# A change to a kernel

A Trainium2 kernel in Tile. Each change is traced through the code before it is run; then its result is given, and at the end why.

## The inputs

From the reference program:

~~~python
D_MODEL = 1024
BATCH = 1
SEQ = 512
DEPTH = 2
CHUNK = 64
N_EVEN = (DEPTH + 1) // 2
N_ODD = DEPTH // 2
EPS = 1e-6
POOL_WINDOWS = (2, 4, 8, 16)
POOL_GROUP = D_MODEL // 8
POOL_WIDTH = POOL_GROUP * len(POOL_WINDOWS)
SC_WIDTH = D_MODEL // 2
SC_GROUPS = 8
CONV_WIDTH = 3
AB_IN = POOL_WIDTH + 3 * SC_WIDTH
AB_OUT = POOL_WIDTH + SC_WIDTH
GLA_HEADS = 4
GLA_DK = D_MODEL // 2
GLA_DV = D_MODEL
GLA_HK = GLA_DK // GLA_HEADS
GLA_HV = GLA_DV // GLA_HEADS
GLA_RANK = 16
GLA_TAU = 16.0
GLA_IN = 2 * GLA_DK + 2 * GLA_DV + GLA_RANK
D_FF = 2816
kernel_name = "hybrid_pool_shortconv_gla_convffn"
_drawn_inputs = setup_inputs
def setup_inputs(seed: int = 0) -> dict:
    key = jax.random.key(seed)
    ks = jax.random.split(key, 24)
    nrm = jax.random.normal
    f = jnp.float32
    return {
        "x": nrm(ks[0], (BATCH, SEQ, D_MODEL), f),
        "mix_norm": 1.0 + 0.02 * nrm(ks[1], (DEPTH, D_MODEL), f),
        "ffn_norm": 1.0 + 0.02 * nrm(ks[2], (DEPTH, D_MODEL), f),
        "ab_w_in": nrm(ks[3], (N_EVEN, D_MODEL, AB_IN), f) * D_MODEL ** -0.5,
        "pool_w": nrm(ks[4], (N_EVEN, len(POOL_WINDOWS), POOL_GROUP, POOL_GROUP), f) * POOL_GROUP ** -0.5,
        "pool_b": 0.02 * nrm(ks[5], (N_EVEN, POOL_WIDTH), f),
        "pool_scale": 1.0 + 0.02 * nrm(ks[6], (N_EVEN, POOL_WIDTH), f),
        "sc_conv_w": nrm(ks[7], (N_EVEN, CONV_WIDTH, SC_WIDTH), f) * CONV_WIDTH ** -0.5,
        "sc_conv_b": 0.02 * nrm(ks[8], (N_EVEN, SC_WIDTH), f),
        "ab_w_out": nrm(ks[9], (N_EVEN, AB_OUT, D_MODEL), f) * AB_OUT ** -0.5,
        "gla_w_in": nrm(ks[10], (N_ODD, D_MODEL, GLA_IN), f) * D_MODEL ** -0.5,
        "gla_w_g2": nrm(ks[11], (N_ODD, GLA_RANK, GLA_DK), f) * GLA_RANK ** -0.5,
        "gla_b_g": 0.1 * nrm(ks[12], (N_ODD, GLA_DK), f),
        "gla_norm": 1.0 + 0.02 * nrm(ks[13], (N_ODD, GLA_HV), f),
        "gla_w_out": nrm(ks[14], (N_ODD, GLA_DV, D_MODEL), f) * GLA_DV ** -0.5,
        "ffn_w_up": nrm(ks[15], (DEPTH, D_MODEL, 2 * D_FF), f) * D_MODEL ** -0.5,
        "ffn_conv_w": nrm(ks[16], (DEPTH, CONV_WIDTH, D_FF), f) * CONV_WIDTH ** -0.5,
        "ffn_conv_b": 0.02 * nrm(ks[17], (DEPTH, D_FF), f),
        "ffn_w_down": nrm(ks[18], (DEPTH, D_FF, D_MODEL), f) * D_FF ** -0.5,
        "final_norm": 1.0 + 0.02 * nrm(ks[19], (D_MODEL,), f),
    }
def setup_inputs(seed=0):
    import zlib
    import numpy as np
    out = dict(_drawn_inputs(seed))
    spreads = {}
    factors = {'ffn_norm': 2.883,
     'pool_b': 3.753,
     'pool_scale': 4.369,
     'sc_conv_b': 4.108,
     'gla_b_g': 3.266,
     'gla_norm': 6.956,
     'ffn_conv_b': 4.32,
     'final_norm': 2.848}
    for name, (base, spread) in spreads.items():
        noise = np.random.default_rng([zlib.crc32(name.encode()), seed]).standard_normal(out[name].shape)
        drawn = base * np.exp(spread * noise) if base else spread * noise
        out[name] = __import__('jax').numpy.asarray(drawn.astype(out[name].dtype))
    for name, factor in factors.items():
        out[name] = (out[name] * factor).astype(out[name].dtype)
    return out
~~~

## The kernel

This version passes the check below. Parts that the changes do not touch are left out, as marked.

~~~python
from contextlib import ExitStack
import concourse.bass as bass
import concourse.tile as tile
from concourse import mybir
from concourse._compat import with_exitstack
F32 = mybir.dt.float32
F32R = mybir.dt.float32r
I32 = mybir.dt.int32
RSQRT_BITS = float(0x5F3759DF)
AF = mybir.ActivationFunctionType
ALU = mybir.AluOpType
P = 128
T = 512
D = 1024
KD = D // P
DFF = 2816
NF = DFF // P
WINDOWS = (2, 4, 8, 16)
CHUNK = 64
NCH = T // CHUNK
NTT = T // P
HEADS = 4
EPS = 1e-6
VG = 1040
RANK = 16
STACK = 96
VG_COLS = (272, 256, 256, 256)
VG_K = ((3, 3, 2), (4, 4), (4, 4), (4, 4))
WBLK = 1024
# ... lines 30 to 36 stand in the diff
HK = KD // 2
QUARTER = HK * P
TILE_ORDER = (0, 4, 1, 5, 2, 6, 3, 7)
UNIT = 1.364
MM = 0.2272
PAIR = 7 * UNIT
PLAIN = 8 * UNIT
NORM = 0.46
PE_AT = {"p1": 0, "p2": 1, "p6": 3, "p5": 5, "p7": 6, "p4": 9, "p3": 11}
LEFT = {
    "p1": ("a1", 0), "p2": ("a1", 1), "p6": ("s2", 0), "p5": ("s31p", 1), "p7": ("s31p", 0), "p4": ("a2", 1),
    "p3": ("a2", 0),
}
# ... lines 50 to 63 stand in the diff
for _name, _w in (
    ("mix0", 8), ("mix1", 8), ("ffn0", 8), ("ffn1", 8), ("fin", 8),
    ("pool_b", 4), ("pool_scale", 4), ("sc_w", 12), ("sc_b", 4),
    ("b_g", 4), ("gnorm", 2),
    ("fw0", 66), ("fw1", 66), ("fb0", 22), ("fb1", 22),
):
    COLS[_name] = _n
    _n += _w
NCOLS = _n
@with_exitstack
def trunk_kernel(ctx, tc, xT, cols, w_first, w_lead, w_ab, w_pool, w_abo, w_vg, w_qk, w_r, w_g2, w_go, w_up, w_dn, w_ds, w_de, out):
    nc = tc.nc
    V, S, G, PE = nc.vector, nc.scalar, nc.gpsimd, nc.tensor
    cp = ctx.enter_context(tc.tile_pool(name="cp", bufs=1))
    big = ctx.enter_context(tc.tile_pool(name="big", bufs=NBIG))
    wp = ctx.enter_context(tc.tile_pool(name="wp", bufs=3))
    wsp = ctx.enter_context(tc.tile_pool(name="wsp", bufs=4))
    hp = ctx.enter_context(tc.tile_pool(name="hp", bufs=2))
    sp = ctx.enter_context(tc.tile_pool(name="sp", bufs=2))
    ps = ctx.enter_context(tc.tile_pool(name="ps", bufs=8, space=bass.MemoryType.PSUM))
    def slot(dt=F32, name="s"):
        return big.tile([P, T], dt, tag="s", name=name)
    stage = {}
    def open_stage(name, bufs=NSIDE):
# ... lines 88 to 90 left out
        stage[name] = stage["stack"].enter_context(tc.tile_pool(name=name, bufs=bufs))
    def side(dt=F32, name="s"):
        return stage["side"].tile([P, T], dt, tag="s", name=name)
    open_stage("side")
    def half(name):
        return hp.tile([P, H], F32, tag="h", name=name)
    def bank(name="ps"):
        return ps.tile([P, T], F32, tag="ps", name=name)
# ... lines 99 to 109 left out
    def lead_load(k0, k1):
        raw = wp.tile([P, WBLK], F32, tag="raw", name="raw_lead")[:, : (k1 - k0) * T]
        src = w_lead[k0 - 1 : k1 - 1].rearrange("k p n -> p k n")
        nc.sync.dma_start(raw.rearrange("p (k n) -> p k n", n=T), src)
        lead.append((raw, k0, k1))
    def x_load(k):
        nc.sync.dma_start(x[k], xT[k * P : (k + 1) * P, :])
    first = wp.tile([P, WBLK], F32, tag="raw", name="raw_lead")[:, : T + KD]
# ... lines 118 to 151 left out
    G.memset(ident, 1.0)
    G.affine_select(ident, ident, [[-1, P]], ALU.is_equal, 0.0, base=0, channel_multiplier=1)
    inv = cp.tile([P, 16], F32, tag="inv", name="inv")
    for t in range(16):
        G.memset(inv[:, t : t + 1], 1.0 / (t + 1))
    def f32(ap):
        return ap.bitcast(F32)
    def split(hi, lo, src):
        S.activation(hi, src, AF.Copy)
        V.tensor_tensor(lo, src, f32(hi), ALU.subtract)
    def down_blocks():
        yield from ((j, k0, kt) for k0, kt in zip(DOWN_AT, DOWN_K) for j in range(4))
        yield from ((j, k0, kt) for j in range(4, KD) for k0, kt in zip(DOWN_AT, DOWN_K))
    def weight_order():
# ... lines 166 to 170 left out
        for l in range(2):
            for j, k0, kt in down_blocks():
                yield w_dn[l, j, :, k0 * P : (k0 + kt) * P], kt, P, SKEW * (l == 1 and j == KD - 1)
            if l == 0:
                off = 0
                for n, ks in zip(VG_COLS, VG_K):
                    for kt in ks:
# ... lines 178 to 186 left out
    def fetch_steps():
        src, kt, n, *skew = next(order)
# ... lines 189 to 191 left out
        raw = wp.tile([P, WBLK], F32, tag="raw", name="raw")[:, :m]
        loads.append(nc.sync.dma_start(raw, src).ins)
        parts = []
        def high():
            parts.append(wsp.tile([P, WPITCH], F32R, tag="hi", name="hi")[:, h0 : h0 + m])
            S.activation(parts[0], raw, AF.Copy)
        def low():
            parts.append(wsp.tile([P, WPITCH], F32R, tag="lo", name="lo")[:, h0 : h0 + m])
            V.tensor_tensor(parts[1], raw, f32(parts[0]), ALU.subtract)
            ready.append([t.rearrange("p (k n) -> p k n", k=kt) for t in parts])
        return high, low
    def fetch():
        high, low = fetch_steps()
        high()
        low()
# ... lines 207 to 224 left out
    def accumulate(out, wh, wl, ah, al, first=True, last=True, step=None, cut=0, loose=False, each=None):
# ... lines 226 to 230 left out
        for i, (w, a) in enumerate(((wh, ah), (wh, al), (wl, ah))):
# ... lines 232 to 251 left out
    def square_acc(k, acc, ts=slice(0, T)):
# ... lines 253 to 258 left out
    def rsqrt_small(dst, ssum, n, width, between=None):
# ... lines 260 to 262 left out
        S.activation(y, ssum, AF.Abs_reciprocal_sqrt, bias=eps_t, scale=1.0 / width)
# ... lines 264 to 268 left out
        V.scalar_tensor_tensor(dst, t, 1.5, y, ALU.add, ALU.mult)
    def norm_wide(acc, width, name="rs"):
# ... lines 271 to 273 left out
        def totals():
            b.append(bank("ss"))
            PE.matmul(b[0], ones_r, ah, start=True, stop=False)
            PE.matmul(b[0], ones_r, al, start=False, stop=True)
        return rs, (
            lambda: S.activation(ah, acc, AF.Copy),
            lambda: V.tensor_tensor(al, acc, f32(ah), ALU.subtract),
# ... lines 281 to 283 left out
            lambda: V.scalar_tensor_tensor(t, b[0], width * EPS, t, ALU.add, ALU.mult),
# ... lines 285 to 287 left out
    def spread_small(y, n):
        b = bank("bc")[:, : n * P]
        for c in range(n):
            PE.matmul(
                b[:, c * P : (c + 1) * P], y[:, c : c + 1].broadcast_to([P, P]), ident, start=True, stop=True
            )
        return b
    def sums(acc, c0=0, n=NTT):
        b = bank("ss")
# ... lines 297 to 299 left out
    def norm_rows(acc, first, second):
        y4 = sp.tile([P, NTT], F32, tag="y4", name="y4")
        rs = slot(name="rs")
        after(first, lambda: rsqrt_small(y4, sums(acc)[:, :NTT], NTT, D))
        after(second, lambda: S.activation(rs, spread_small(y4, NTT), AF.Copy))
        return y4, rs
    def conv_steps(u, wname, bname, j, nj):
        acc = []
        def tap(i):
# ... lines 309 to 311 left out
            else:
                a = acc[0][:, i:]
                V.scalar_tensor_tensor(a, u[:, : T - i], col(wname, (2 - i) * nj + j), a, ALU.mult, ALU.add)
# ... lines 315 to 323 left out
    lo_t, hi_t = slice(0, H), slice(H, T)
    k1, k2 = range(HK), range(HK, KD)
    def mix_parts(i, gname, minus_gain):
        m = {}
        def scale():
            m["x"] = slot(name="xg")
            S.activation(m["x"], x[i], AF.Copy, scale=col(gname, i))
        def first_sum():
# ... lines 332 to 335 left out
            V.tensor_tensor(m["t"][0][:, lo_t], xg[:, lo_t], xg[:, hi_t], ALU.subtract)
        def sums():
            xg, x2 = m["x"], x[i + HK]
            first_sum()
            ta, tb = m["t"]
            gain, minus = col(gname, i + HK), minus_gain[:, i : i + 1]
            V.scalar_tensor_tensor(tb[:, lo_t], x2[:, hi_t], gain, ta[:, lo_t], ALU.mult, ALU.add)
            V.scalar_tensor_tensor(tb[:, hi_t], x2[:, lo_t], minus, tb[:, lo_t], ALU.mult, ALU.add)
            V.scalar_tensor_tensor(ta[:, hi_t], x2[:, hi_t], gain, xg[:, hi_t], ALU.mult, ALU.subtract)
        def high():
            m["h"] = {}
            for n in (1, 0):
                m["h"][n] = slot(F32R, "th")
                S.activation(m["h"][n], m["t"][n], AF.Copy)
        def low():
            parts = {}
            for n in (1, 0):
                lo = slot(F32R, "tl")
                V.tensor_tensor(lo, m["t"][n], f32(m["h"][n]), ALU.subtract)
                parts[n] = m["h"][n], lo
            return parts
        return scale, first_sum, sums, high, low
    def operands(mixed):
        def of_x(ks, ts):
            return [xh[k][:, ts] for k in ks], [xl[k][:, ts] for k in ks]
        def of_mix(n, ts):
            return [mixed[i][n][0][:, ts] for i in k1], [mixed[i][n][1][:, ts] for i in k1]
        return {
            "p1": lambda: of_x(k1, lo_t), "p2": lambda: of_x(k2, lo_t), "p3": lambda: of_x(k2, hi_t),
            "p5": lambda: of_mix(0, lo_t), "p7": lambda: of_mix(0, hi_t),
            "p6": lambda: of_mix(1, lo_t), "p4": lambda: of_mix(1, hi_t),
        }
    events = []
    def at(t, fn):
        events.append((t, len(events), fn))
    planned = (mybir.EngineType.PE, mybir.EngineType.DVE, mybir.EngineType.Activation)
    tail = {}
    def run_plan():
        steps = sorted(events, key=lambda e: e[:2])
        events.clear()
        with tc.manual_schedule(engines=set(planned)):
            for n, (_, _, fn) in enumerate(steps):
# ... lines 378 to 390 left out
    def seven_weights(src, base, pool, sums, behind=False, lead=None, later=0.0, begin=(26.0, 20.0, 15.4, 9.7), early=0.0):
        w = {}
        def load_sum():
            s31 = w["s31"] = stage[pool].tile([P, WBLK], F32, tag="sum", name="s31", bufs=sums)
            part = src[:, None, D : D + QUARTER].broadcast_to([P, 2, QUARTER])
            nc.sync.dma_start(s31.rearrange("p (a n) -> p a n", a=2), part)
        def add_sum():
            part = src.rearrange("p (a n) -> p a n", a=4)[:, 0:4:3, :]
            G.dma_start(w["s31"].rearrange("p (a n) -> p a n", a=2), part, accum_op=ALU.add)
        def load_left():
            w["raw", 0] = wp.tile([P, WBLK], F32, tag="raw", name="raw")
            nc.sync.dma_start(w["raw", 0], src[:, :D])
        def load_right():
            w["raw", 1] = wp.tile([P, WBLK], F32, tag="raw", name="raw")
            nc.sync.dma_start(w["raw", 1][:, QUARTER:], src[:, D + QUARTER :])
        def tiles(kind, wide):
            if wide:
                return wsp.tile([P, WPITCH], F32R, tag=kind, name=kind)[:, SKEW : SKEW + WBLK]
            tag, bufs = "s" + kind[0], 2 if pool == "up" else 1
            return stage[pool].tile([P, T + 64], F32R, tag=tag, name=tag, bufs=bufs)[:, SKEW : SKEW + T]
        def high(name, src, wide=True):
            h = tiles("hi", wide)
            S.activation(h, src(), AF.Copy)
            w[name] = (h, src)
        def low(name, wide=True):
            h, src = w[name]
            lo = tiles("lo", wide)
            V.tensor_tensor(lo, src(), f32(h), ALU.subtract)
            w[name] = (h, lo)
        def s2_sum():
            s2 = w["raw", 1][:, :QUARTER]
            V.scalar_tensor_tensor(
                s2, w["s31"][:, QUARTER:], -1.0, w["raw", 0][:, :QUARTER], ALU.mult, ALU.subtract
            )
        def s4_sum():
            s2 = w["raw", 1][:, :QUARTER]
            V.tensor_tensor(s2, w["raw", 0][:, QUARTER:], s2, ALU.subtract)
        def queued_sum():
            with tc.issue_after(loads[-1]):
                load_sum()
        at(base - begin[0], queued_sum if behind else load_sum)
        at(base - begin[1], add_sum)
        steps = (
            (lambda: high("a1", lambda: w["raw", 0])), (lambda: low("a1")), (lambda: high("s31p", lambda: w["s31"])),
            s2_sum, (lambda: high("s2", lambda: w["raw", 1][:, :QUARTER], False)), (lambda: low("s2", False)),
            s4_sum, (lambda: high("a2", lambda: w["raw", 1])), (lambda: low("s31p")), (lambda: low("a2")),
        )
        when = (-6.75, -4.35, -2.7, -2.4, -1.65, -0.95, -0.3, 1.55, 1.5, 3.3)
# ... lines 439 to 445 stand in the diff
            when = ((-9.5, -7.6, 2.6, -8.3, -7.0, -6.0, -5.3, -4.5, 4.3, -2.6), (-3.9, -1.9, -1.2, -2.4, -1.65, -0.95, -0.3, 2.4, 1.5, 4.6))[lead]
        at(base - (18.0 if lead == 0 else begin[2]), load_left)
        at(base - (13.0 if lead == 0 else begin[3]), load_right)
        for n, (t, step) in enumerate(zip(when, steps)):
            at(base + t + ((0, 0, 1.2, 1.2, 0.6, 0.6)[lead or 0] if 3 <= n <= 6 else later if n == 0 else 0.0) - (early if n < 7 else 0.0), step)
# ... lines 451 to 477 stand in the diff
            b[out] = bank("st" + out)
        piece, side = LEFT[name]
# ... lines 480 to 487 stand in the diff
            for k in range(len(a)):
                PE.matmul(
                    b[out][:, ts], wt[k], a[k],
                    start=first and i == 0 and k == 0, stop=i == 2 and k == len(a) - 1,
                    skip_group_check=True,
                )
    def negated(gname, t):
        minus = sp.tile([P, HK], F32, tag="mg", name="minus_gain", bufs=1)
        at(t, lambda: V.tensor_scalar(minus, colt[:, COLS[gname] + HK : COLS[gname] + KD], -1.0, None, ALU.mult))
        return minus
    def mix_out(name, gname, acc, lead, fetched):
        mixed = [None] * HK
        tile = 3 * KD * MM
# ... lines 501 to 503 left out
        def part(n, ks, first, last):
            if first:
                o[n] = (bank(name), *ready.pop(0))
            out, h, lo = o[n]
            accumulate(out, h[:, ks, :], lo[:, ks, :], y_h[ks], y_l[ks], first, last, loose=True)
        for ks, first in ((slice(0, 6), True), (slice(6, KD), False)):
            for n in range(lead):
                at(t, lambda n=n, ks=ks, first=first: part(n, ks, first, not first))
                t += 3 * (ks.stop - ks.start) * MM
                ends[n] = t
        for n in range(lead, KD):
            at(t, lambda n=n: part(n, slice(0, KD), True, True))
# ... lines 516 to 520 left out
        parts = [mix_parts(i, gname, minus) for i in range(HK)]
        sq = {}
        def outputs(n, j, e):
            def low():
                V.scalar_tensor_tensor(xl[j], x[j], col(gname, j), f32(xh[j]), ALU.mult, ALU.subtract)
            def square():
                sq[n] = acc if n == 0 else slot(name="sq")
                S.activation(sq[n], x[j], AF.Square)
                if 0 < n < KD - 1 and n != 2:
                    G.dma_start(acc if n % 2 else sq[2], sq[n], accum_op=ALU.add)
            def add_square():
                V.tensor_tensor(acc, acc, sq[2], ALU.add)
                V.tensor_tensor(acc, acc, sq[n], ALU.add)
            at(e + 0.1, lambda: V.tensor_tensor(x[j], o[n][0], x[j], ALU.add))
            at(e + 0.9, lambda: S.activation(xh[j], x[j], AF.Copy, scale=col(gname, j)))
            if j < HK:
                at(e + 1.6, parts[j][0])
                at(e + 2.3, square)
                at(e + 1.8, low)
                at(e + 3.0, parts[j][1])
            else:
                _, _, sums, high, split_low = parts[j - HK]
                def done():
                    mixed[j - HK] = split_low()
                at(e + 1.0, sums)
                at(e + 1.9, low)
                at(e + 2.0, high)
# ... lines 548 to 551 left out
        for n, j in enumerate(TILE_ORDER):
            outputs(n, j, ends[n])
        return mixed
    def ffn(l, acc, mixed, finish, ahead, halves_last=False):
        rs, norm = norm_wide(acc, D)
        rhs = {}
        ms = [None] * NF
        def conv_at(j, base, q):
            def tap(i):
                if i == 0:
                    q["tap"] = conv_steps(q["u"], f"fw{l}", f"fb{l}", j, NF)
# ... lines 563 to 570 left out
        def seven(j, base):
# ... lines 572 to 577 left out
            def keep(dst):
                S.activation(dst, b["x"][:, :H], AF.Copy)
            def keep_p1():
                q["k"] = slot(name="kk")
                keep(q["k"][:, lo_t])
# ... lines 583 to 585 left out
            def u_high():
                q["u"] = slot(name="u")
                V.scalar_tensor_tensor(q["u"][:, hi_t], b["yz"][:, hi_t], -1.0, q["k3"], ALU.mult, ALU.subtract)
            def u_scaled():
                V.tensor_tensor(q["u"], q["u"], rs, ALU.mult)
            for name, out, first, ts in (
                ("p1", "x", True, lo_t), ("p2", "yz", True, lo_t), ("p6", "x", False, lo_t), ("p5", "yz", False, hi_t),
                ("p7", "x", False, lo_t), ("p4", "x", False, lo_t), ("p3", "yz", False, hi_t),
            ):
                apart = j in (0, NF - 1)
                if apart and name == "p3":
                    out, first = "w", True
                when = PE_AT_FIRST if j == 0 else PE_AT_LAST if j == NF - 1 else PE_AT
                t = base + when[name] * UNIT + (NORM if j == 0 and when[name] > 4 else 0.0)
                for i in range(3) if j == 0 and name in ("p2", "p3") else (None,):
                    wait = 1.5 * UNIT if (name, i) == ("p2", 2) else (i or 0) * UNIT / 3
                    at(t + wait, lambda a=(name, out, first, ts, i, j == 0 and name in ("p2", "p3")): product(*a))
            late = UNIT + NORM if j == 0 else 0.0
            at(base + 1.45, keep_p1)
            at(base + (5.1 if j == 0 else 5.5 if j < 6 else 6.05), lambda: keep(q["k"][:, hi_t]))
# ... lines 606 to 608 left out
            at(after + 4.1, lambda: S.activation(q["u"][:, lo_t], b["x"][:, :H], AF.Copy, scale=-1.0))
            at(after + 4.5, u_scaled)
            conv_at(j, after, q)
            at(after + 10.4, lambda: V.tensor_tensor(q["k"], b["yz"], q["k"], ALU.add))
            if apart:
                hi_k = lambda: q["k"][:, hi_t]
                at(after + 10.5, lambda: V.tensor_tensor(hi_k(), b["w"][:, hi_t], hi_k(), ALU.add))
# ... lines 616 to 624 left out
        def mix_m(i, t):
            def low_part():
                if i % 2 == 0:
                    mixed_m["b1", i // 2] = slot(F32R, "bh"), slot(F32R, "bl")
                h, lo = [b[:, i % 2 * H : i % 2 * H + H] for b in mixed_m["b1", i // 2]]
                mixed_m["p1", i] = h, lo
                split(h, lo, ms[DOWN_LEFT[i]][:, lo_t])
            def right_part():
                h, lo = slot(F32R, "bh"), slot(F32R, "bl")
                split(h, lo, ms[DOWN_RIGHT[i]])
                mixed_m["p2", i] = h[:, lo_t], lo[:, lo_t]
                mixed_m["p3", i] = h[:, hi_t], lo[:, hi_t]
            def sums():
                m1, m2 = ms[DOWN_LEFT[i]], ms[DOWN_RIGHT[i]]
                V.tensor_tensor(m1[:, lo_t], m1[:, lo_t], m1[:, hi_t], ALU.subtract)
                V.tensor_tensor(m1[:, hi_t], m2[:, hi_t], m1[:, hi_t], ALU.subtract)
                V.tensor_tensor(m2[:, hi_t], m1[:, lo_t], m2[:, hi_t], ALU.add)
                V.tensor_tensor(m2[:, lo_t], m2[:, hi_t], m2[:, lo_t], ALU.subtract)
            def ta_part():
                h, lo = (xh[i], xl[i]) if i < HK else (slot(F32R, "eh"), slot(F32R, "el"))
                split(h, lo, ms[DOWN_LEFT[i]])
                mixed_m["p5", i] = h[:, lo_t], lo[:, lo_t]
                mixed_m["p7", i] = h[:, hi_t], lo[:, hi_t]
            def tb_part():
                h, lo = (xh[HK + i], xl[HK + i]) if i < HK else (slot(F32R, "eh"), slot(F32R, "el"))
                split(h, lo, ms[DOWN_RIGHT[i]])
                mixed_m["p6", i] = h[:, hi_t], lo[:, hi_t]
                mixed_m["p4", i] = h[:, lo_t], lo[:, lo_t]
            at(t, low_part)
            at(t + 0.4, right_part)
            at(t + 1.1, sums)
            at(t + 3.4, ta_part)
            at(t + 4.0, tb_part)
        for t, part in zip((5.9, 6.3, 7.99 * UNIT, 11.5, 12.0, 12.7, 13.4, 14.1), norm):
            at(t, part)
        def gelu_table():
            ready_in = sp.tile([P, 1], F32, tag="warm", name="warm", bufs=1)
            S.activation(ready_in, f32(ones_r)[:, 0:1], AF.Gelu)
        at(16.9, gelu_table)
        seven(0, 0.0)
        base = 5 * UNIT
        for j in range(1, NF):
            seven(j, base)
            base += PAIR + NORM * (j == 1)
        base -= PAIR
        at(base + 5.6, lambda: open_stage("dn", NDOWN))
        for t in (5.8, 6.6, 8.0, 10.3, 10.9, 11.5, 14.5, 15.2, 16.4, 17.6, 18.3, 19.0):
            at(base + t, split_m)
        for i in range(HD):
            mix_m(i, base + 20.5 + 6.2 * i)
        o, late, ops = {}, {}, {}
        def down(j, k0, kt):
            h, lo = ready.pop(0)
            first = j not in o
            if j not in o:
                o[j] = bank("dn")
            accumulate(o[j], h, lo, mh[k0 : k0 + kt], ml[k0 : k0 + kt], first, k0 + kt == NPLAIN, loose=True)
        def down_half(half, k0, kt):
            if half == 0:
                late[k0] = ready.pop(0)
            h, lo = late[k0]
            ts = slice(half * H, half * H + H)
            if k0 == 0:
                o["half"] = bank("dn")
            accumulate(
                o["half"][:, :H], h, lo,
                [m[:, ts] for m in mh[k0 : k0 + kt]], [m[:, ts] for m in ml[k0 : k0 + kt]],
                k0 == 0, k0 + kt == NPLAIN, each=tick,
            )
        def down_seven(p, base):
# ... lines 695 to 717 stand in the diff
            at(base + 3 * DOWN_UNIT + 0.1, lambda: keep("kk", hi_t))
            at(base + 4 * DOWN_UNIT + 0.2, lambda: add_p5("kk"))
            at(base + 5 * DOWN_UNIT + 0.1, lambda: keep("uu", hi_t))
            at(base + 5 * DOWN_UNIT + 0.6, lambda: add_p5("uu"))
            at(base + 7 * DOWN_UNIT + 0.1, lambda: keep("uu", lo_t))
            return q
        def add_x(j, out, ts=slice(0, T)):
            V.tensor_tensor(out, out, rs[:, ts], ALU.mult)
            V.tensor_tensor(x[j][:, ts], out, x[j][:, ts], ALU.add)
        def add_left(p):
            kk = parts[p]["kk"]
            V.tensor_tensor(kk, o[2 * p], kk, ALU.add)
            add_x(2 * p, kk)
        def add_right(p):
            uu = parts[p]["uu"]
            V.tensor_tensor(uu, o[2 * p + 1], uu, ALU.subtract)
            add_x(2 * p + 1, uu)
        def early_right(p):
# ... lines 736 to 738 left out
            V.tensor_tensor(x[j], x[j], q["uu"], ALU.subtract)
        t = base + 9 * UNIT
        blocks = list(down_blocks())
        parts = {}
        def plain_down(j, n=None):
            nonlocal t
            while blocks and n != 0 and (blocks[0][0] == j or (j == 0 and blocks[0][0] < 4)):
                jj, k0, kt = blocks.pop(0)
                n = n and n - 1
                first = t < base + 9.5 * UNIT
                block(t - 16.0, t - (9.3 if first else 6.0), t - (7.0 if first else 4.5))
                if halves_last and jj == KD - 1:
                    at(t, lambda a=(0, k0, kt): down_half(*a))
                    t += 1.5 * kt * MM
                else:
                    at(t, lambda a=(jj, k0, kt): down(*a))
                    t += 3 * kt * MM
        def sevens(p):
            nonlocal t
            parts[p] = down_seven(p, t)
            t += 7 * DOWN_UNIT
        def done_left(p, late=0.0):
            at(t + late + 0.3, lambda: add_left(p))
            at(t + late + 2.3, lambda: finish(2 * p))
        def done_right(p, t):
# ... lines 764 to 776 stand in the diff
                for i in range(KD - 2):
                    at(t + 0.5 + 1.3 * i, lambda i=i: pre_split(i, "mix1"))
            plain_down(j, n)
        if halves_last:
            at(t, lambda: add_x(KD - 1, o["half"][:, :H], lo_t))
            at(t, lambda: finish(KD - 1, 0))
            for k0, kt in zip(DOWN_AT, DOWN_K):
                at(t, lambda a=(1, k0, kt): down_half(*a))
                t += 1.5 * kt * MM
            at(t, lambda: add_x(KD - 1, o["half"][:, :H], hi_t))
            at(t, lambda: finish(KD - 1, 1))
        else:
            done_right(HK - 1, t + 0.3)
        for i in range(ahead):
# ... lines 791 to 793 left out
    pus = [bank("pu") for g in range(4)]
    parts = {}
    def lead_split(n):
        raw, k0, k1 = lead[n]
        hi = wsp.tile([P, WPITCH], F32R, tag="hi", name="hi_lead")[:, : (k1 - k0) * T]
        lo = wsp.tile([P, WPITCH], F32R, tag="lo", name="lo_lead")[:, : (k1 - k0) * T]
        if n < 2:
            for c in (slice(0, 2 * P), slice(2 * P, T)):
                V.tensor_copy(hi[:, c], raw[:, c])
            for c in (slice(0, 2 * P), slice(2 * P, T)):
                V.tensor_tensor(lo[:, c], raw[:, c], f32(hi[:, c]), ALU.subtract)
        else:
            split(hi, lo, raw)
        for k in range(k0, k1):
            parts[k] = [t[:, (k - k0) * T : (k - k0 + 1) * T] for t in (hi, lo)]
    def lead_x(k):
        S.activation(xh[k], x[k], AF.Copy, scale=gains[:, k : k + 1])
        V.scalar_tensor_tensor(xl[k], x[k], gains[:, k : k + 1], f32(xh[k]), ALU.mult, ALU.subtract)
    def lead_products(k):
        for i, (w, a) in enumerate(((0, xh), (1, xh), (0, xl))):
# ... lines 814 to 818 left out
    with tc.manual_schedule(engines=set(planned)):
# ... lines 820 to 838 left out
        rs, norm = norm_wide(acc, D)
# ... lines 840 to 842 left out
        first_pc = bank("pc")
# ... lines 844 to 851 left out
    def pool_front(g, win, pu):
# ... lines 853 to 855 left out
        while sh < win:
            nxt = slot(name="pt")
            S.activation(nxt[:, :sh], cur[:, :sh], AF.Copy)
            V.tensor_tensor(nxt[:, sh:], cur[:, sh:], cur[:, : T - sh], ALU.add)
            cur, sh = nxt, sh * 2
        p = side(name="pp")
        V.scalar_tensor_tensor(p, cur, 1.0 / win, u, ALU.mult, ALU.subtract)
        V.tensor_tensor(p[:, :win], cur[:, :win], inv[:, :win], ALU.mult)
        V.tensor_tensor(p[:, :win], p[:, :win], u[:, :win], ALU.subtract)
        ph = side(F32R, "ph")
        pl = side(F32R, "pl")
        split(ph, pl, p)
        after(3 + 2 * g, lambda: pool_back(g, ph, pl))
    def pool_back(g, ph, pl):
        o = bank("po")
# ... lines 871 to 874 left out
        V.tensor_scalar(ya, o, col("pool_b", g), col("pool_scale", g), ALU.add, ALU.mult)
        split(y_h[g], y_l[g], ya)
    pw_raw = wp.tile([P, WBLK], F32, tag="raw", name="raw_pw")[:, : 4 * P]
    pw_h, pw_l = side(F32R, "pwh"), side(F32R, "pwl")
# ... lines 879 to 882 left out
    for g, win in enumerate(WINDOWS):
# ... lines 884 to 908 left out
    G.memset(starts, 1.0)
    for c in range(NCH):
        G.memset(starts[:, c * CHUNK : c * CHUNK + 1], 0.0)
    maskf = slot(name="maskf")
    G.memset(maskf, 1.0)
    mask3 = maskf.rearrange("p (a c) -> p a c", a=NTT)
    G.affine_select(mask3, mask3, [[0, NTT], [1, P]], ALU.is_ge, 0.0, base=0, channel_multiplier=-1)
    mask = slot(I32, "mask")
    att_t = [slot(name="att") for i in range(2)]
    for i in range(2):
        G.memset(att_t[i], 0.0)
    open_stage("gla")
    def v_tile(c):
        return slot(name="vt") if c == NTT - 1 else stage["gla"].tile([P, T], F32, tag="v", name="vt", bufs=NSIDE - 2)
    vtok = [[v_tile(c) for _ in range(2)] for c in range(NTT)]
    gl = [sp.tile([P, STACK], F32, tag="gl", name="gl", bufs=4) for _ in range(NTT)]
    for c in range(NTT):
        G.memset(gl[c], 0.0)
# ... lines 927 to 938 left out
    def g2_split():
        S.activation(g2, g2_raw, AF.Copy)
        V.tensor_tensor(g2[64:STACK, :], g2_raw[64:STACK, :], f32(g2[64:STACK, :]), ALU.subtract)
    def low_rank():
        gb = bank("glT")
        for c in range(NTT):
            PE.transpose(gb[:STACK, c * P : (c + 1) * P], gl[c], ident)
        S.activation(glT, gb[:STACK, :], AF.Copy)
        V.tensor_tensor(glT[32:64, :], gb[32:64, :], f32(glT[32:64, :]), ALU.subtract)
# ... lines 948 to 957 left out
        S.activation(e, e, AF.Exp, scale=-1.0)
    def log_gate2(h):
        e = heads[h]["e"]
        S.activation(e, e, AF.Ln, bias=1.0)
# ... lines 962 to 981 left out
        S.activation(bc, bc, AF.Exp, scale=1.0 / 16.0)
        S.activation(ek, ek, AF.Exp, scale=1.0 / 16.0)
# ... lines 984 to 989 left out
        h, lo = ready.pop(0)
# ... lines 991 to 1008 left out
    wide = [P, NTT, CHUNK]
# ... lines 1010 to 1113 left out
    def out_gate(h, e, t, split):
# ... lines 1115 to 1117 left out
        def high():
            y_h[i] = slot(F32R, "yh")
            S.activation(y_h[i], sil[i], AF.Copy)
        def low():
            y_l[i] = slot(F32R, "yl")
            V.tensor_tensor(y_l[i], sil[i], f32(y_h[i]), ALU.subtract)
# ... lines 1124 to 1126 left out
    def mix_in_plan(i, t):
        scale, _, sums, high, low = mix_parts(i, "mix1", minus_gain)
# ... lines 1129 to 1148 left out
    for b, (n, ks) in enumerate(zip(VG_COLS, VG_K)):
# ... lines 1150 to 1176 left out
    def pair(src, kind, h, between=None, early=0.0, begin=(26.0, 20.0, 15.4, 9.7), calm=None):
# ... lines 1178 to 1181 left out
        left, right = ("q", "k") if kind == "qk" else ("r", "n")
        def product(name):
            if not pair_ops:
                pair_ops.update(operands(mixed))
            out, first, ts = {
# ... lines 1187 to 1198 left out
            V.tensor_tensor(q[left], b["yz"], q[left], ALU.add)
# ... lines 1200 to 1297 left out
    def last(j, half=None):
# ... lines 1299 to 1301 left out
        if half is None:
            square_acc(j, acc)
            S.activation(x[j], x[j], AF.Copy, scale=col("fin", j))
# ... lines 1305 to 1308 left out
        ts = slice(half * 256, half * 256 + 256)
        sq = slot(name="sq")[:, :256]
        S.activation(sq, x[j][:, ts], AF.Square)
        y2 = sp.tile([P, 2], F32, tag="y2", name="y2")
        b = []
        def part(i, t):
            if not b:
                b.append(bank("ss"))
# ... lines 1317 to 1321 left out
        def root():
            y = sp.tile([P, 2], F32, tag="v2", name="y")
            t = sp.tile([P, 2], F32, tag="t2", name="t")
            S.activation(y, b[0][:, :2], AF.Abs_reciprocal_sqrt, bias=eps_t, scale=1.0 / D)
            V.scalar_tensor_tensor(t, b[0][:, :2], D * EPS, y, ALU.add, ALU.mult)
            V.scalar_tensor_tensor(t, t, -0.5 / D, y, ALU.mult, ALU.mult)
            V.scalar_tensor_tensor(y2, t, 1.5, y, ALU.add, ALU.mult)
        if half == 0:
            S.activation(x[j][:, ts], x[j][:, ts], AF.Copy, scale=col("fin", j))
            def both():
                part(0, acc[:, ts])
# ... lines 1333 to 1341 left out
        V.tensor_scalar(xf, x[j][:, ts], col("fin", j), None, ALU.mult)
        scale_first((4, 6))
        to = [[bank("to") for e in range(2)] for c in range(2)]
        def turn(k):
            for c in range(2):
                at = ts.start + c * P
                src = xf[:, c * P : (c + 1) * P] if k == j else x[k][:, at : at + P]
                PE.transpose(to[c][k // 4][:, k % 4 * P : k % 4 * P + P], src, ident)
        for k in range(5):
            turn(k)
        part(0, acc[:, ts])
# ... lines 1353 to 1356 left out
        for c in range(2):
            res = [slot(name="res") for e in range(2)]
            S.activation(res[0], to[c][0], AF.Copy, scale=y2[:, c : c + 1])
# ... lines 1360 to 1363 left out
    def scale_first(ks):
        ts, b = slice(0, 256), tokens[0]
        for k in ks:
            o3 = x3[:, k : k + 2, ts]
            V.tensor_tensor(o3, o3, b[:, None, :256].broadcast_to([P, 2, 256]), ALU.mult)
            nc.sync.dma_start(first_out[k * P : (k + 2) * P, :].rearrange("(a p) t -> p a t", p=P), o3)
    ffn(1, acc, mixed, last, 0, True)
_OUTS = [((2, D, T // 2), "float32")]
def _blocks(w, n):
    k = w.shape[0] // P
    b = w.shape[1] // n
    return w.reshape(k, P, b, n).transpose(2, 1, 0, 3).reshape(b, P, k * n)
def kernel(**inputs):
    import numpy as np
    import concourse.bacc as _bacc
    from concourse.bass_utils import run_bass_kernel_spmd as _run
    a = {k: np.asarray(v) for k, v in inputs.items()}
    def chunks(v):
        return v.reshape(-1, P).T
# ... lines 1383 to 1390 left out
    vg = np.concatenate([gw[:, 1024:1280], gw[:, 3072:3088], gw[:, 1280:2048]], axis=1).reshape(KD, P, VG)
    parts, c0 = [], 0
    for n, ks in zip(VG_COLS, VG_K):
        k0 = 0
        for kt in ks:
            parts.append(vg[k0 : k0 + kt, :, c0 : c0 + n].transpose(1, 0, 2).reshape(P, kt * n))
# ... lines 1397 to 1402 left out
    for l in range(2):
        b = _blocks(a["ffn_w_up"][l], P)
        up.append(np.concatenate([b[NF:], b[:NF]], axis=2))
    host = {
        "xT": a["x"][0].T,
        "cols": cols,
        "w_first": np.concatenate([chunks(a["mix_norm"][0]), a["ab_w_in"][0][:P, : 4 * P]], axis=1),
        "w_lead": a["ab_w_in"][0][P:, : 4 * P].reshape(KD - 1, P, 4 * P),
        "w_ab": _blocks(a["ab_w_in"][0][:, 4 * P :], P),
        "w_pool": a["pool_w"][0].transpose(1, 0, 2).reshape(P, 4 * P),
        "w_abo": _blocks(a["ab_w_out"][0], P),
        "w_vg": np.concatenate(parts, axis=1),
        "w_qk": np.concatenate([_blocks(gw[:, :512], P), _blocks(gw[:, 512:1024], P)], axis=2),
        "w_r": _blocks(gw[:, 2048:3072], P).reshape(HEADS, 2, P, D).transpose(0, 2, 1, 3).reshape(HEADS, P, 2 * D),
        "w_g2": g2,
        "w_go": _blocks(a["gla_w_out"][0], P),
        "w_up": np.stack(up),
        "w_dn": np.stack([_blocks(a["ffn_w_down"][l][: NPLAIN * P], P) for l in range(2)]),
        "w_ds": np.stack([
            _blocks(a["ffn_w_down"][l][NPLAIN * P : NPLAIN * P + D], P).reshape(HK, 2, P, D).transpose(0, 2, 1, 3).reshape(HK, P, 2 * D)
# ... lines 1423 to 1433 stand in the diff
        arrays[f"in_{name}"] = v
        args.append(nc.dram_tensor(f"in_{name}", v.shape, mybir.dt.from_np(v.dtype), kind="ExternalInput").ap())
    for i, (shape, dtype) in enumerate(_OUTS):
        dt = mybir.dt.from_np(np.dtype(dtype))
        args.append(nc.dram_tensor(f"out_{i}", shape, dt, kind="ExternalOutput").ap())
    with tile.TileContext(nc) as tc:
        trunk_kernel(tc, *args)
    r = _run(nc, [arrays], core_ids=[0])
    o = r.results[0]["out_0"]
    return np.concatenate([o[0].T, o[1].reshape(T // 2, D)])[None]
~~~

## The check

Each version is built for the chip and then run in the instruction-level simulator with its race detector on. The run must end, and the outputs must be finite and agree with the reference within bounds. A version can fail by a data race, a semaphore race, a deadlock, NaN or inf, wrong values, a read of memory that it has not written, or a refusal by the build. The simulator fills memory that was never written with NaN and refuses most reads of bytes that still belong to an earlier tile. Tile gives a tile its slot at its first write; tiles of one tag take their slots in the order in which the code first writes them, while other ready work may be reordered; a deadlock over slots is found when the kernel is built.

## Change 1, to the kernel above

~~~diff
--- before.py
+++ after.py
@@ -30,7 +30,7 @@
 WPITCH = WBLK + 64
 SKEW = 19
 VG_SKEW = 48
-NBIG = 45
+NBIG = 48
 NSIDE = 8
 AHEAD = 1
 H = T // 2
@@ -50,14 +50,15 @@
 DOWN_SEVEN = ("p1", "p2", "p6", "p5", "p7", "p3", "p4")
 PE_AT_FIRST = {"p1": 0, "p2": 1, "p3": 2, "p6": 3, "p5": 4, "p7": 7, "p4": 9}
 PE_AT_LAST = {"p1": 0, "p2": 1, "p6": 3, "p5": 5, "p7": 6, "p3": 7, "p4": 8}
-HD = HK + 1
+HD = HK + 2
 NPLAIN = NF - 2 * HD
-DOWN_K = (6, 6)
-DOWN_AT = (0, 6)
+DOWN_K = (5, 5)
+DOWN_AT = (0, 5)
+EXTRA = 2 * P
 DOWN_UNIT = UNIT * HD / HK
-EXTRA_AT = {"a1": 0, "s31p": 2, "s2": 4, "a2": 5}
-DOWN_LEFT = [NPLAIN + i for i in range(HK)] + [NF - 2]
-DOWN_RIGHT = [NPLAIN + HK + i for i in range(HK)] + [NF - 1]
+EXTRA_AT = {"a1": (0, 0), "s31p": (0, 2), "s2": (1, 0), "a2": (1, 1)}
+DOWN_LEFT = [NPLAIN + i for i in range(HK)] + [NF - 4, NF - 3]
+DOWN_RIGHT = [NPLAIN + HK + i for i in range(HK)] + [NF - 2, NF - 1]
 NDOWN = 6
 COLS = {}
 _n = 0
@@ -439,7 +440,7 @@
         if pool == "up":
             when = (*when[:7], *((2.2, 1.5, 4.4) if lead is not None else (0.4, 1.5, 3.3)))
         if pool == "dn":
-            when = (-4.0, -2.9, 0.1, -2.6, -2.0, -0.7, -0.1, 2.5, 1.4, 4.5)
+            when = (-4.0, -2.9, 0.6, -2.6, -2.0, -0.7, -0.1, 4.3, 1.9, 6.3)
         if pool == "gla":
             when = (-6.75, -4.35, -2.1, -1.6, -0.9, -0.2, 0.5, 4.4, 1.5, 5.3)
         if lead is not None and lead < 2:
@@ -451,27 +452,37 @@
         return w
     def extra_weights(src, base):
         e = {}
+        blocks = src.rearrange("p (a n) -> p a n", a=4)
         def load():
-            e["raw"] = wp.tile([P, WBLK], F32, tag="raw", name="raw_e")[:, : 7 * P]
-            nc.sync.dma_start(e["raw"][:, : 2 * P], src[:, : 2 * P])
-            e["r"] = e["raw"].rearrange("p (a n) -> p a n", n=P)
-            nc.sync.dma_start(e["r"][:, 2:4, :], src[:, None, 2 * P : 3 * P].broadcast_to([P, 2, P]))
-            nc.sync.dma_start(e["r"][:, 6, :], src[:, 3 * P :])
+            e["raw", 0] = wp.tile([P, WBLK], F32, tag="raw", name="raw_e")
+            nc.sync.dma_start(e["raw", 0][:, : 2 * EXTRA], src[:, : 2 * EXTRA])
+            e["s31"] = e["raw", 0][:, 2 * EXTRA :].rearrange("p (a n) -> p a n", a=2)
+            nc.sync.dma_start(e["s31"], blocks[:, 2:3, :].broadcast_to([P, 2, EXTRA]))
+        def load_right():
+            e["raw", 1] = wp.tile([P, WBLK], F32, tag="raw", name="raw_e")[:, : 3 * EXTRA]
+            nc.sync.dma_start(e["raw", 1][:, 2 * EXTRA :], src[:, 3 * EXTRA :])
+        def add_sum():
+            G.dma_start(e["s31"], blocks[:, 0:4:3, :], accum_op=ALU.add)
         def sums():
-            r = e["r"]
-            V.tensor_tensor(r[:, 2:4, :], r[:, 2:4, :], r[:, 0:7:6, :], ALU.add)
-            V.scalar_tensor_tensor(r[:, 4, :], r[:, 3, :], -1.0, r[:, 0, :], ALU.mult, ALU.subtract)
-            V.tensor_tensor(r[:, 5, :], r[:, 1, :], r[:, 4, :], ALU.subtract)
-        def high():
-            e["hi"] = wsp.tile([P, WPITCH], F32R, tag="hi", name="hi_e")[:, SKEW : SKEW + 7 * P]
-            S.activation(e["hi"], e["raw"], AF.Copy)
-        def low():
-            e["lo"] = wsp.tile([P, WPITCH], F32R, tag="lo", name="lo_e")[:, SKEW : SKEW + 7 * P]
-            V.tensor_tensor(e["lo"], e["raw"], f32(e["hi"]), ALU.subtract)
-        at(base - 12.0, load)
-        at(base - 7.0, sums)
-        at(base - 3.0, high)
-        at(base - 1.7, low)
+            r, left = e["raw", 1], e["raw", 0]
+            V.scalar_tensor_tensor(r[:, :EXTRA], left[:, 3 * EXTRA :], -1.0, left[:, :EXTRA], ALU.mult, ALU.subtract)
+            V.tensor_tensor(r[:, EXTRA : 2 * EXTRA], left[:, EXTRA : 2 * EXTRA], r[:, :EXTRA], ALU.subtract)
+        def high(i):
+            wide = e["raw", i].shape[1]
+            e["hi", i] = wsp.tile([P, WPITCH], F32R, tag="hi", name="hi_e")[:, SKEW : SKEW + wide]
+            S.activation(e["hi", i], e["raw", i], AF.Copy)
+        def low(i):
+            wide = e["raw", i].shape[1]
+            e["lo", i] = wsp.tile([P, WPITCH], F32R, tag="lo", name="lo_e")[:, SKEW : SKEW + wide]
+            V.tensor_tensor(e["lo", i], e["raw", i], f32(e["hi", i]), ALU.subtract)
+        at(base - 14.0, load)
+        at(base - 10.0, add_sum)
+        at(base - 8.0, load_right)
+        at(base - 4.5, sums)
+        at(base - 3.0, lambda: high(0))
+        at(base - 1.7, lambda: low(0))
+        at(base - 1.2, lambda: high(1))
+        at(base + 0.3, lambda: low(1))
         return e
     def seven_product(w, b, ops, name, out, first, ts, only=None, low_last=False, extra=None):
         if out not in b:
@@ -480,8 +491,9 @@
         ks = [slice(side * QUARTER + k * P, side * QUARTER + (k + 1) * P) for k in range(HK)]
         h, lo = [[t[:, c] for c in ks] for t in w[piece]]
         if extra:
-            c = (EXTRA_AT[piece] + side) * P
-            h, lo = h + [extra["hi"][:, c : c + P]], lo + [extra["lo"][:, c : c + P]]
+            i, c = EXTRA_AT[piece]
+            ks = [slice((c + side) * EXTRA + k * P, (c + side) * EXTRA + (k + 1) * P) for k in range(HD - HK)]
+            h, lo = [x0 + [extra[e, i][:, c] for c in ks] for x0, e in ((h, "hi"), (lo, "lo"))]
         ah, al = ops[name]()
         for i in range(3) if only is None else (only,):
             wt, a = ((h, ah), (lo, ah), (h, al))[i] if low_last else ((h, ah), (h, al), (lo, ah))[i]
@@ -695,23 +707,26 @@
             w = seven_weights(w_ds[l, p], base, "dn", 2)
             extra = extra_weights(w_de[l, p], base)
             b, q = {}, {}
+            x_t, z_t = (lo_t, hi_t) if p % 2 == 0 else (hi_t, lo_t)
             def product(name):
                 if not ops:
                     for n in LEFT:
                         ops[n] = lambda n=n: [[mixed_m[n, i][e] for i in range(HD)] for e in range(2)]
                 b["yz"] = o.get(2 * p)
+                if "xz" not in b:
+                    b["xz"] = o["xz"] = o.get("xz") or bank("stxz")
                 out, first, ts = {
-                    "p1": ("x", True, lo_t), "p2": ("yz", False, lo_t), "p6": ("x", False, lo_t),
-                    "p5": ("z", True, lo_t), "p7": ("x", False, lo_t), "p3": ("yz", False, hi_t),
-                    "p4": ("x", False, lo_t),
+                    "p1": ("xz", True, x_t), "p2": ("yz", False, lo_t), "p6": ("xz", False, x_t),
+                    "p5": ("xz", True, z_t), "p7": ("xz", False, x_t), "p3": ("yz", False, hi_t),
+                    "p4": ("xz", False, x_t),
                 }[name]
                 seven_product(w, b, ops, name, out, first, ts, extra=extra)
             def keep(tile, ts):
                 if tile not in q:
                     q[tile] = slot(name=tile)
-                S.activation(q[tile][:, ts], b["x"][:, lo_t], AF.Copy)
+                S.activation(q[tile][:, ts], b["xz"][:, x_t], AF.Copy)
             def add_p5(tile):
-                V.tensor_tensor(q[tile][:, hi_t], b["z"][:, lo_t], q[tile][:, hi_t], ALU.add)
+                V.tensor_tensor(q[tile][:, hi_t], b["xz"][:, z_t], q[tile][:, hi_t], ALU.add)
             for n, name in enumerate(DOWN_SEVEN):
                 at(base + n * DOWN_UNIT, lambda name=name: product(name))
             at(base + 1 * DOWN_UNIT + 0.1, lambda: keep("kk", lo_t))
@@ -764,13 +779,13 @@
             at(t, lambda: add_right(p))
             at(t + 2.4, lambda: finish(2 * p + 1))
         plain_down(0)
-        plain_down(4)
-        plain_down(5, 1)
-        for p, (j, n) in enumerate(((5, 1), (6, 1), (6, 1), (7, 2))):
+        for j in range(4, KD - 1):
+            plain_down(j)
+        for p, (j, n) in enumerate(((7, 0), (7, 0), (7, 0), (7, 2))):
             sevens(p)
-            done_left(p, 4.2 if n == 1 else 0.0)
+            done_left(p)
             if p < HK - 1:
-                done_right(p, t + 1.5 * n * NPLAIN * MM + 3.2)
+                done_right(p, t + 3.2)
             elif halves_last:
                 at(t + 0.5, lambda: early_right(p))
             else:
@@ -1423,11 +1438,11 @@
             for l in range(2)
         ]),
         "w_de": np.stack([
-            _blocks(a["ffn_w_down"][l][NPLAIN * P + D :], P).reshape(HK, 2, P, 2 * P).transpose(0, 2, 1, 3).reshape(HK, P, 4 * P)
+            _blocks(a["ffn_w_down"][l][NPLAIN * P + D :], P).reshape(HK, 2, P, 4 * P).transpose(0, 2, 1, 3).reshape(HK, P, 8 * P)
             for l in range(2)
         ]),
     }
-    nc = _bacc.Bacc("TRN2", target_bir_lowering=False, num_devices=1, dynamic_dma_scratch_size=8192)
+    nc = _bacc.Bacc("TRN2", target_bir_lowering=False, num_devices=1, dynamic_dma_scratch_size=2048)
     arrays, args = {}, []
     for name, v in host.items():
         v = np.ascontiguousarray(v)
~~~

### Trace

1. The diff, hunk by hunk.
 - `NBIG` goes 45 to 48: three more [P, 512] F32 slots in `big`.
 - `HD` goes 5 to 6, so `NPLAIN` = 22 - 12 = 10. `DOWN_K` is (5, 5), `DOWN_AT` is (0, 5), `EXTRA` is 256. `EXTRA_AT` becomes pairs and `DOWN_LEFT`/`DOWN_RIGHT` have six entries each.
 - The `when` tuple for pool "dn" is retimed.
 - `extra_weights` now uses two `wp` tiles of tag "raw", an accumulating DMA, and two "hi" and two "lo" tiles of `wsp`.
 - `seven_product` appends two extra k tiles per product.
 - `down_seven` merges PSUM banks x and z into one bank, `o["xz"]`, kept across p.
 - The plain blocks of j = 4, 5, 6 now all come before the sevens.
 - `w_de` is reshaped and the DMA scratch falls from 8192 to 2048.

2. Constants. `DOWN_LEFT` = 10..13, 18, 19 and `DOWN_RIGHT` = 14..17, 20, 21. Rows of `w_ds` start at tile 10 and cover 8 tiles, 10..17. `w_de` holds tiles 18..21. `_blocks` gives [8, P, 4·128]; the reshape to (4, 2, P, 512), transposed, gives [4, P, 1024]. The row is therefore four blocks of 256: (j even, tiles 18–19), (j even, tiles 20–21), (j odd, 18–19), (j odd, 20–21). This matches the layout of `w_ds` at `QUARTER` scale, so the host side agrees.

3. Space. `big` gains 3 × 2048 = 6144 bytes per partition and the scratch gives back 8192 - 2048 = 6144 bytes, a net change of zero if the scratch is taken per partition. The stage pools do not grow in printed lines. Is 2048 enough for the accumulating DMAs? `add_sum` for the extras has 128 × 2 runs of 1 KiB. The Trainium skill does not give the ring capacity for this setting, so nothing is concluded.

4. Extra sums by content. E0 (`e["raw", 0]`) = [b0, b1, b2+b0, b2+b3]: the broadcast writes b2 twice and `blocks[:, 0:4:3, :]` adds b0 and b3. E1 = [-(b2+b3)-b0, b1 minus that, b3]. For the main weights, `s31` = [q2+q0, q2+q3], s2 = -s31[1]-q0, s4 = q1-s2, then q3. The forms match. `EXTRA_AT`: a1 at E0 column 0, s31p at E0 column 2·256, s2 at E1 column 0, a2 at E1 column 256. With `side` added, a2 side 0 gives s4 and side 1 gives q3. The indices hold.

5. The first write of `e["s31"]` is a sync DMA and the accumulate is issued from GpSimd. Tile tracks that pair by tile access, so the dependency gets a semaphore wait.

6. Slots of tag "raw": `wp = ... tile_pool(name="wp", bufs=3)`, which the diff leaves alone. For one pair with `lead` None and default `begin`, the first writes in plan order are:
 - L, `load_left`, at base - 15.4
 - E0, `load`, at base - 14.0
 - R, `load_right` of `seven_weights`, at base - 9.7
 - E1, `load_right` of `extra_weights`, at base - 8.0.
 That is four tiles. Is one of L, E0 or R finished before E1 must be readable?

7. Last readers with the new "dn" tuple (the offset for steps 3..6 is 0 with `lead` None):
 - L: `high("a1")` at -4.0, `low("a1")` at -2.9, `s2_sum` at -2.6, `s4_sum` at -0.1.
 - E0: `sums` at -4.5, `high(0)` at -3.0, `low(0)` at -1.7.
 - R: `s2_sum` writes it at -2.6; `high("a2")` at 4.3 and `low("a2")` at 6.3 read it.
 The earliest release of any is E0's, after `low(0)` at -1.7, an instruction of VectorE.

8. Who needs E1 before that? `sums` at base - 4.5, two VectorE instructions. The first, `V.scalar_tensor_tensor(r[:, :EXTRA], ...)`, writes E1; the second reads those bytes and writes E1 too. At that point E1 must own a slot. Its DMA was traced earlier and is its first write, so that DMA waits for a slot.

9. Can VectorE run `low(0)` or `s4_sum` ahead of `sums`? `run_plan` sorts the events and traces them inside `tc.manual_schedule(engines=set(planned))`, and `planned` holds PE, DVE and Activation. The plan order on DVE is therefore kept: `sums` (-4.5) precedes `low("a1")` (-2.9), `low(0)` (-1.7) and `s4_sum` (-0.1). The strict FIFO of that engine, as the Trainium skill's PSUM page states it, rules out overtaking once issued. The cycle is: `sums` needs E1; E1 needs a slot; the slot needs `low(0)` or `s4_sum`; those stand behind `sums`.

10. Could an older tile leave a slot? L, E0 and R are three simultaneous owners of a three-slot tag, so older tiles are already out. The next pair's loads are later and only add demand. The old code had three per pair, L, E (-12.0) and R (-9.7), which fitted exactly. The deadlock holds for p = 0 already.

11. PSUM count. o[0..6] take seven banks and `xz` the eighth. o[7], or `o["half"]`, comes after the sevens, when `add_left(0)` has freed a bank. The `7, 0` entries make `plain_down` do nothing, since its loop demands `n != 0`. This place fits in the printed lines; bank use inside the omitted parts of `finish` is not shown.

12. Accumulation in `xz`, p = 0: p1 starts on `lo_t`, p6 adds there, then p5 is `("xz", True, z_t)` with start on `hi_t` of the same bank. The Trainium skill's page on PSUM says such a start clears the written bits of the whole 2 KiB bank on those quadrants. The next product, p7, has first False on `x_t`; its first matmul meets cleared bits and overwrites p1 + p6. `keep("uu", ...)` then takes a sum without p1 + p6, finite and wrong. The up stage itself relies on this clearing, through p2 True on `lo_t` followed by p5 False on `hi_t`. `skip_group_check=True` lets it through.

13. Ranking. Two faults stand. The slot cycle on tag "raw" follows from the fixed DVE order on every schedule and is met when the kernel is built. The cleared accumulation in `xz` would only appear as wrong values once a run completes. The expected first failure is a deadlock over `wp` slots, with wrong values behind it.

Verdict before the run: it deadlocks (chance of passing: 3 in 100).

### Result

The version deadlocked.

~~~text
DeadlockException: Deadlock detected!
Tile s31_4609 (needed by I-4610, InstDMACopy from kernel.py::397) is waiting for a slot of tag 'sum' of pool 'dn' (bufs=2); all of that tag's slots are held by s31_4331, s31_4455.
Tile raw_e_4493 (needed by I-4494, InstDMACopy from kernel.py::463) is waiting for a slot of tag 'raw' of pool 'wp' (bufs=3); all of that tag's slots are held by raw_4418, raw_4483, raw_e_4430.
If the tiles on a line above must be live at the same time, raise bufs= for their tag or give some of them another tag.
  line 1454, in kernel: with tile.TileContext(nc) as tc:
~~~

## Trying a fix

Steps 6 to 10 found it: raw_e_4493 is E1, and raw_4418, raw_e_4430 and raw_4483 are L, E0 and R in three slots. The `sum` line follows from it. E1 becomes a view of E0, filled after `low(0)`; step 12's `p5` start is mended too.

~~~diff
--- before.py
+++ after.py
@@ -460,5 +460,5 @@
             nc.sync.dma_start(e["s31"], blocks[:, 2:3, :].broadcast_to([P, 2, EXTRA]))
         def load_right():
-            e["raw", 1] = wp.tile([P, WBLK], F32, tag="raw", name="raw_e")[:, : 3 * EXTRA]
+            e["raw", 1] = e["raw", 0][:, : 3 * EXTRA]
             nc.sync.dma_start(e["raw", 1][:, 2 * EXTRA :], src[:, 3 * EXTRA :])
         def add_sum():
@@ -478,10 +478,10 @@
         at(base - 14.0, load)
         at(base - 10.0, add_sum)
-        at(base - 8.0, load_right)
-        at(base - 4.5, sums)
         at(base - 3.0, lambda: high(0))
         at(base - 1.7, lambda: low(0))
-        at(base - 1.2, lambda: high(1))
-        at(base + 0.3, lambda: low(1))
+        at(base - 1.6, load_right)
+        at(base - 1.5, sums)
+        at(base + 1.6, lambda: high(1))
+        at(base + 2.6, lambda: low(1))
         return e
     def seven_product(w, b, ops, name, out, first, ts, only=None, low_last=False, extra=None):
@@ -718,5 +718,5 @@
                 out, first, ts = {
                     "p1": ("xz", True, x_t), "p2": ("yz", False, lo_t), "p6": ("xz", False, x_t),
-                    "p5": ("xz", True, z_t), "p7": ("xz", False, x_t), "p3": ("yz", False, hi_t),
+                    "p5": ("xz", False, z_t), "p7": ("xz", False, x_t), "p3": ("yz", False, hi_t),
                     "p4": ("xz", False, x_t),
                 }[name]
~~~

Each pair again needs three `raw` tiles. Both splits of E0 precede its overwriting, and `sums` reads `b2+b3` at columns the reload of `b3` leaves alone. `p1` clears the bank's bits, so `p5` overwrites its half without a start and `p1 + p6` survives. No space is added. The risks left are `big` slots and banks in left-out lines, and the smaller DMA scratch. Chance of passing: 77 in 100.

The patched version passed the check.

The pass confirms that three `raw` slots suffice once E1 is a view of E0, and that the `big` slots, banks and scratch hold; it was not run on a chip. The patch cures the fault. In exchange, E1's load and the writes of `sums` must wait for E0's splits. Raising `bufs` of `wp` would take 4096 more bytes per partition, which the pools of this kernel do not leave free; that was not tried. The `p5` hunk was not run alone.

## Why change 1 failed

The rule, which follows from `bufs=3` and the sorted plan, is that a tile beyond a tag's slots may not be needed by an instruction for which every release of a slot must wait. Here the wait is the order of one engine; it can also run through dependences across engines. Before the change, one `raw_e` tile per pair protected these lines.

The second rule, from the Trainium skill's PSUM page, is that a start clears the written bits of its whole bank on the quadrants written, so no product may carry one while an earlier sum in that bank and those quadrants is still to be added to. The `p1` of each pair may carry one, since the sums of the pair before are complete.

On a chip. The build stops while the instructions are being ordered, so no program exists and nothing reaches a chip.

The trace in hindsight. The verdict before the run was right, and by the real cause. Steps 6 to 9 decided it, and they hold. The result bears out step 10: no older tile held a slot of the tag at the stall.

The passing run settles what steps 3 and 11 left open for this check: with the scratch of 2048 and the shared bank kept, the patched version builds and its values agree. Step 12's fault was never seen in a run, since the failing version did not build and the patched version takes the start of `p5` away. It rests on the rule about written bits.

To carry over. When a change adds a tile to a tag under a fixed instruction order, list the tag's first writes and last readers in plan order. Check that the tile beyond `bufs` is not needed by an instruction for which every releasing reader must wait, by the order of its own engine or through a dependence on another.
